# Moving the memory-key projections from the cross-attention phase into the tail of the mixer phase, with new buffer homes for the memory operands and keys

A Trainium2 kernel in Tile, reviewed for correctness before it was run.

## The reference

~~~python
import math
import jax
import jax.numpy as jnp
from jax import lax
import numpy as np
D_MODEL = 1024
BATCH = 1
SEQ = 512
DEPTH = 2
MEM_LEN = 256
SB_HEADS = 8
SB_HEAD_DIM = 64
SB_WIDTH = SB_HEADS * SB_HEAD_DIM
SB_BLOCK = 128
GDN_HEADS = 4
GDN_HEAD_DIM = 128
GDN_WIDTH = GDN_HEADS * GDN_HEAD_DIM
GDN_CHUNK = 64
CONV_WIDTH = 4
MIX_WIDTH = SB_WIDTH + GDN_WIDTH
OFF_SB = 3 * SB_WIDTH
OFF_GQKV = OFF_SB + 3 * GDN_WIDTH
OFF_GZ = OFF_GQKV + GDN_WIDTH
OFF_GA = OFF_GZ + GDN_HEADS
N_IN = OFF_GA + GDN_HEADS
XATTN_HEADS = 4
XATTN_HEAD_DIM = D_MODEL // XATTN_HEADS
D_FF = 2816
RMS_EPS = 1e-6
L2_EPS = 1e-6
kernel_name = "hymba_sb_gdn_macaron_memory_trunk"
F32 = jnp.float32
def rms_norm(x, gain, eps=RMS_EPS):
    xf = x.astype(F32)
    y = xf * lax.rsqrt(jnp.mean(xf * xf, axis=-1, keepdims=True) + eps)
    return (y * gain.astype(F32)).astype(x.dtype)
def l2_normalize(x, eps=L2_EPS):
    xf = x.astype(F32)
    return xf * lax.rsqrt(jnp.sum(xf * xf, axis=-1, keepdims=True) + eps)
def swiglu_ffn(x, w_in, w_out):
    gate, up = jnp.split(x @ w_in, 2, axis=-1)
    return (jax.nn.silu(gate) * up) @ w_out
def stick_breaking_attention(q, k, v):
    B, H, S, Dh = q.shape
    scale = Dh ** -0.5
    outs = []
    for blk in range(S // SB_BLOCK):
        q0 = blk * SB_BLOCK
        q1 = q0 + SB_BLOCK
        qb = q[:, :, q0:q1]
        kb = k[:, :, :q1]
        vb = v[:, :, :q1]
        z = jnp.einsum('bhtd,bhsd->bhts', qb, kb, preferred_element_type=F32) * scale
        t_idx = q0 + jnp.arange(SB_BLOCK)[:, None]
        s_idx = jnp.arange(q1)[None, :]
        causal = s_idx < t_idx
        log_beta = jax.nn.log_sigmoid(z)
        log_1m_beta = jnp.where(causal, log_beta - z, 0.0)
        between = lax.cumsum(log_1m_beta, axis=3, reverse=True) - log_1m_beta
        a = jnp.where(causal, jnp.exp(log_beta + between), 0.0)
        outs.append(jnp.einsum('bhts,bhsd->bhtd', a.astype(v.dtype), vb))
    return jnp.concatenate(outs, axis=2)
def causal_depthwise_conv(x, w):
    K, C = w.shape
    return lax.conv_general_dilated(
        x, w[:, None, :].astype(x.dtype), window_strides=(1,), padding=[(K - 1, 0)],
        dimension_numbers=('NWC', 'WIO', 'NWC'), feature_group_count=C)
def gated_delta_rule(q, k, v, g, beta):
    B, H, S, Dk = q.shape
    Dv = v.shape[-1]
    C = GDN_CHUNK
    N = S // C
    q = q * (Dk ** -0.5)
    def chunks(t):
        return t.reshape(B, H, N, C, *t.shape[3:])
    q, k, v, g, beta = chunks(q), chunks(k), chunks(v), chunks(g), chunks(beta)
    g = jnp.cumsum(g, axis=-1)
    tril_incl = jnp.tril(jnp.ones((C, C), dtype=bool))
    strict = jnp.tril(jnp.ones((C, C), dtype=bool), -1)
    diff = g[..., :, None] - g[..., None, :]
    decay = jnp.where(tril_incl, jnp.exp(jnp.where(tril_incl, diff, 0.0)), 0.0)
    kbeta = k * beta[..., None]
    lower = jnp.where(strict, jnp.einsum('bhnck,bhnek->bhnce', kbeta, k) * decay, 0.0)
    eye = jnp.eye(C, dtype=F32)
    rhs = jnp.concatenate([v * beta[..., None], kbeta * jnp.exp(g)[..., None]], axis=-1)
    sol = lax.linalg.triangular_solve(lower + eye, rhs, left_side=True, lower=True)
    u = sol[..., :Dv]
    w = sol[..., Dv:]
    qk = jnp.where(tril_incl, jnp.einsum('bhnck,bhnek->bhnce', q, k) * decay, 0.0)
    q_dec = q * jnp.exp(g)[..., None]
    g_last = g[..., -1]
    k_to_end = k * jnp.exp(g_last[..., None] - g)[..., None]
    def step(state, xs):
        q_i, qk_i, u_i, w_i, gl_i, kend_i = xs
        v_new = u_i - jnp.einsum('bhck,bhkv->bhcv', w_i, state)
        o_i = (jnp.einsum('bhck,bhkv->bhcv', q_i, state)
               + jnp.einsum('bhce,bhev->bhcv', qk_i, v_new))
        state = (state * jnp.exp(gl_i)[..., None, None]
                 + jnp.einsum('bhck,bhcv->bhkv', kend_i, v_new))
        return state, o_i
    xs = tuple(jnp.moveaxis(t, 2, 0) for t in (q_dec, qk, u, w, g_last, k_to_end))
    state0 = jnp.zeros((B, H, Dk, Dv), F32)
    _, o = lax.scan(step, state0, xs)
    return jnp.moveaxis(o, 0, 2).reshape(B, H, S, Dv)
def hybrid_mixer(xn, w_in, conv_w, a_log, dt_bias, sb_out_norm, gdn_out_norm, w_out):
    B, S, _ = xn.shape
    proj = xn @ w_in
    sb_qkv, gdn_qkv, gdn_z, gdn_a, gdn_b = jnp.split(
        proj, [OFF_SB, OFF_GQKV, OFF_GZ, OFF_GA], axis=-1)
    def to_heads(t, h, d):
        return t.reshape(B, S, h, d).transpose(0, 2, 1, 3)
    sq, sk, sv = (to_heads(t, SB_HEADS, SB_HEAD_DIM) for t in jnp.split(sb_qkv, 3, axis=-1))
    sb = stick_breaking_attention(sq, sk, sv)
    sb = rms_norm(sb, sb_out_norm.reshape(SB_HEADS, 1, SB_HEAD_DIM))
    sb = sb.transpose(0, 2, 1, 3).reshape(B, S, SB_WIDTH)
    gdn_qkv = jax.nn.silu(causal_depthwise_conv(gdn_qkv, conv_w))
    gq, gk, gv = (to_heads(t, GDN_HEADS, GDN_HEAD_DIM) for t in jnp.split(gdn_qkv, 3, axis=-1))
    gq, gk = l2_normalize(gq), l2_normalize(gk)
    beta = jax.nn.sigmoid(gdn_b.astype(F32)).transpose(0, 2, 1)
    g = (-jnp.exp(a_log.astype(F32))
         * jax.nn.softplus(gdn_a.astype(F32) + dt_bias.astype(F32))).transpose(0, 2, 1)
    go = gated_delta_rule(gq, gk, gv.astype(F32), g, beta)
    go = go.transpose(0, 2, 1, 3)
    go = rms_norm(go, gdn_out_norm) * jax.nn.silu(
        gdn_z.reshape(B, S, GDN_HEADS, GDN_HEAD_DIM).astype(F32))
    go = go.reshape(B, S, GDN_WIDTH).astype(xn.dtype)
    return jnp.concatenate([sb, go], axis=-1) @ w_out
def memory_cross_attention(xn, memn, w_q, w_kv, w_o):
    B, S, D = xn.shape
    M = memn.shape[1]
    q = (xn @ w_q).reshape(B, S, XATTN_HEADS, XATTN_HEAD_DIM)
    k, v = jnp.split(memn @ w_kv, 2, axis=-1)
    k = k.reshape(B, M, XATTN_HEADS, XATTN_HEAD_DIM)
    v = v.reshape(B, M, XATTN_HEADS, XATTN_HEAD_DIM)
    s = jnp.einsum('bshd,bmhd->bhsm', q, k, preferred_element_type=F32) * (XATTN_HEAD_DIM ** -0.5)
    p = jax.nn.softmax(s, axis=-1).astype(v.dtype)
    o = jnp.einsum('bhsm,bmhd->bshd', p, v).reshape(B, S, D)
    return o @ w_o
def setup_inputs(seed: int = 0) -> dict:
    key = jax.random.key(seed)
    ks = jax.random.split(key, 24)
    L, D = DEPTH, D_MODEL
    def normal(k, shape, scale):
        return jax.random.normal(k, shape, F32) * scale
    def gain(k, shape):
        return 1.0 + 0.02 * jax.random.normal(k, shape, F32)
    dt = jnp.exp(jax.random.uniform(ks[9], (L, GDN_HEADS), F32, math.log(1e-3), math.log(1e-1)))
    return {
        "x": normal(ks[0], (BATCH, SEQ, D), 1.0),
        "mem": normal(ks[1], (BATCH, MEM_LEN, D), 1.0),
        "ffn1_norm": gain(ks[2], (L, D)),
        "ffn1_w_in": normal(ks[3], (L, D, 2 * D_FF), D ** -0.5),
        "ffn1_w_out": normal(ks[4], (L, D_FF, D), D_FF ** -0.5),
        "mix_norm": gain(ks[5], (L, D)),
        "w_in": normal(ks[6], (L, D, N_IN), D ** -0.5),
        "conv_w": normal(ks[7], (L, CONV_WIDTH, 3 * GDN_WIDTH), CONV_WIDTH ** -0.5),
        "a_log": jnp.log(jax.random.uniform(ks[8], (L, GDN_HEADS), F32, 1.0, 16.0)),
        "dt_bias": dt + jnp.log(-jnp.expm1(-dt)),
        "sb_out_norm": gain(ks[10], (L, SB_WIDTH)),
        "gdn_out_norm": gain(ks[11], (L, GDN_HEAD_DIM)),
        "w_out": normal(ks[12], (L, MIX_WIDTH, D), MIX_WIDTH ** -0.5),
        "xattn_norm": gain(ks[13], (L, D)),
        "mem_norm": gain(ks[14], (L, D)),
        "xattn_w_q": normal(ks[15], (L, D, D), D ** -0.5),
        "xattn_w_kv": normal(ks[16], (L, D, 2 * D), D ** -0.5),
        "xattn_w_o": normal(ks[17], (L, D, D), D ** -0.5),
        "ffn2_norm": gain(ks[18], (L, D)),
        "ffn2_w_in": normal(ks[19], (L, D, 2 * D_FF), D ** -0.5),
        "ffn2_w_out": normal(ks[20], (L, D_FF, D), D_FF ** -0.5),
        "final_norm": gain(ks[21], (D,)),
    }
def reference(x, mem, ffn1_norm, ffn1_w_in, ffn1_w_out, mix_norm, w_in, conv_w, a_log, dt_bias,
              sb_out_norm, gdn_out_norm, w_out, xattn_norm, mem_norm, xattn_w_q, xattn_w_kv,
              xattn_w_o, ffn2_norm, ffn2_w_in, ffn2_w_out, final_norm):
    h = x
    for l in range(DEPTH):
        h = h + 0.5 * swiglu_ffn(rms_norm(h, ffn1_norm[l]), ffn1_w_in[l], ffn1_w_out[l])
        h = h + hybrid_mixer(rms_norm(h, mix_norm[l]), w_in[l], conv_w[l], a_log[l], dt_bias[l],
                             sb_out_norm[l], gdn_out_norm[l], w_out[l])
        h = h + memory_cross_attention(rms_norm(h, xattn_norm[l]), rms_norm(mem, mem_norm[l]),
                                       xattn_w_q[l], xattn_w_kv[l], xattn_w_o[l])
        h = h + 0.5 * swiglu_ffn(rms_norm(h, ffn2_norm[l]), ffn2_w_in[l], ffn2_w_out[l])
    return rms_norm(h, final_norm)
_drawn_inputs = setup_inputs
def setup_inputs(seed=0):
    import zlib
    import numpy as np
    out = dict(_drawn_inputs(seed))
    spreads = {}
    factors = {'ffn1_norm': 4.309,
     'sb_out_norm': 3.773,
     'gdn_out_norm': 6.051,
     'xattn_norm': 8.0,
     'mem_norm': 8.0,
     'ffn2_norm': 6.569,
     'final_norm': 2.732}
    for name, (base, spread) in spreads.items():
        noise = np.random.default_rng([zlib.crc32(name.encode()), seed]).standard_normal(out[name].shape)
        drawn = base * np.exp(spread * noise) if base else spread * noise
        out[name] = jnp.asarray(drawn.astype(out[name].dtype))
    for name, factor in factors.items():
        out[name] = (out[name] * factor).astype(out[name].dtype)
    return out
~~~

## The kernel before

This version passed the check below.

Parts that the change does not touch are left out, as marked.

~~~python
import concourse.bass as bass
import concourse.tile as tile
from concourse import mybir
F32 = mybir.dt.float32
F32R = mybir.dt.float32r
BF16 = mybir.dt.bfloat16
I32 = mybir.dt.int32
AF = mybir.ActivationFunctionType
ALU = mybir.AluOpType
PSUM = bass.MemoryType.PSUM
P = 128
D = 1024
S = 512
M = 256
DEPTH = 2
KD = D // P
NT = S // P
NF = 22
FGROUPS = ((0, 8), (8, 16), (16, 22))
SBH = 8
W_BUFS = 4
GH = 4
XH = 4
EPS = 1e-6
NEG = -1e30
LEVELS = (1, 2, 4, 8, 16, 32, 64)
BLK = 32
C_ID, C_TRI, C_ONE, C_BD, C_LV = (i * P for i in range(5))
C_BI = C_LV + len(LEVELS) * P
C_BO = C_BI + BLK
C_END = C_BO + 2
G_F1, G_MX, G_XA, G_ME, G_F2, G_SB, G_GD, G_CV, G_AL, G_DT, G_LAYER = (
    0, 8, 16, 24, 32, 40, 44, 45, 93, 97, 101)
G_END = DEPTH * G_LAYER + 8
class Trunk:
# ... lines 36 to 48 left out
    def sb(self, shape, tag, dt=F32, bufs=1):
        return self.pool.tile(shape, dt, tag=tag, name=self.name(tag), bufs=bufs)
    def slot(self, tag, dt=F32, shape=(P, S)):
        return self.sb(list(shape), tag, dt)
    def turn(self, key, names):
        i = self.rot.get(key, 0)
        self.rot[key] = i + 1
        return names[i % len(names)]
    def bank(self, key, names, shape=(P, S)):
        tag = self.turn(key, names)
        return self.ppool.tile(list(shape), F32, tag=tag, name=self.name(tag), bufs=1)
    def mark(self, name, lat=0.0):
        self.ev[name] = self.clk + lat
    def weave(self, *threads):
        ready = {t: 0.0 for t in threads}
        while ready:
# ... lines 65 to 87 left out
    def setup(self):
# ... lines 89 to 98 left out
        first = [self.wpool.tile([P, KD * P], F32, tag="wraw", name=self.name("wraw"), bufs=3) for _ in range(2)]
# ... lines 100 to 126 left out
        nc.vector.memset(self.cv[:, 0:4], 0.0)
    def gain(self, layer, off, k=0):
        o = layer * G_LAYER + off + k
        return self.gn[:, o:o + 1]
    def split_act(self, hi, src, scale=None):
        if scale is None:
            self.nc.scalar.copy(hi, src)
# ... lines 134 to 137 left out
    def load(self, src):
        raw = self.wpool.tile([P, KD * P], F32, tag="wraw", name=self.name("wraw"), bufs=3)
# ... lines 140 to 145 left out
    def unit(self, raw):
        n = raw.shape[1]
        hi = self.wpool.tile([P, KD * P], F32R, tag="whi", name=self.name("whi"), bufs=W_BUFS)
        lo = self.wpool.tile([P, KD * P], F32R, tag="wlo", name=self.name("wlo"), bufs=W_BUFS)
# ... lines 150 to 152 left out
    PIECES = {0: 2, 2: 4, 4: 8}
    def piece(self, k):
        return slice(k * P, self.PIECES[k] * P)
    def first(self, k):
        cs = self.piece(k)
        for i, raw in enumerate(self.loaded):
            if k == 0:
                self.ahead.append(tuple(self.wpool.tile([P, KD * P], F32R, tag=t, name=self.name(t), bufs=W_BUFS)
# ... lines 161 to 171 left out
    def part(self, *srcs):
        n = sum(t.shape[1] for t in srcs)
        hi = self.wpool.tile([P, KD * P], F32R, tag="whi", name=self.name("whi"), bufs=W_BUFS)[:, :n]
        lo = self.wpool.tile([P, KD * P], F32R, tag="wlo", name=self.name("wlo"), bufs=W_BUFS)[:, :n]
# ... lines 176 to 182 left out
    def mm3(self, out, l, r, start, stop, skip=False):
        self.mm(out, l[0], r[0], start=start, stop=False, skip_group_check=skip)
        self.mm(out, l[0], r[1], start=False, stop=False, skip_group_check=skip)
        self.mm(out, l[1], r[0], start=False, stop=stop, skip_group_check=skip)
    def products(self, count, x, banks, n=S, kn=None, apart=False):
        us = [self.take() for _ in range(count)]
        ps = [self.bank("dense", banks) for _ in range(count)]
# ... lines 190 to 224 left out
    def rows(self, bank, cols, nt=NT):
        for t in range(nt):
            self.mm(bank[:, t * P:(t + 1) * P], cols[:, t:t + 1].to_broadcast([P, P]),
                                  self.ident, start=t == 0, stop=True, skip_group_check=t > 0)
    def to_x(self, k, src, scale=None):
        hi, lo = self.slot(f"xh{k}", F32R), self.slot(f"xl{k}", F32R)
        self.split_act(hi, src, scale)
# ... lines 232 to 236 left out
        return hi, lo
    def squares(self, k, slots, cols=slice(0, S), add=True):
        nc = self.nc
        h = self.h[k][:, cols]
# ... lines 241 to 249 left out
    def norm(self, layer, off, sq_slots):
# ... lines 251 to 258 left out
        return x
    def rms_columns(self, banks, cols=slice(0, S), last=None):
        nt = (cols.stop - cols.start) // P
        b = self.bank("rms", banks)
# ... lines 263 to 268 left out
        return self.rsqrt(ms, nt, "rn") if last is None else self.rsqrt_log(ms, nt, "rn")
    def rms(self, banks, *waits):
        yield waits[0]
        self.rt = self.rms_columns(banks)
# ... lines 273 to 277 left out
        self.mark("rb")
    def rms_rows(self, banks, *waits):
        yield waits[0]
        b = self.bank("rms", banks)
# ... lines 282 to 289 left out
    WHOLE = 5
    G_SLOTS = [*(f"s{i}" for i in range(20, 27)), *(f"x{c}{i}" for c in "hl" for i in range(KD))]
    X_SLOTS = [f"s{i}" for i in (35, 36, 37, 39, *range(12, 20))]
    @classmethod
    def ffn_plan(cls, w_in, w_out):
        r = []
        for i, (f0, f1) in enumerate(FGROUPS):
# ... lines 297 to 300 left out
    SQ = ("s0", "s1", "s34")
    def ffn(self, layer, off, *beside, out=None):
# ... lines 303 to 305 left out
        if out is not None:
            beside = (self.final(out),)
        self.weave(self.rms(("b6", "b7"), *waits), *beside, self.ffn_parts(layer, off),
                   self.ffn_dense(x, out is not None))
    def ffn_parts(self, layer, off):
# ... lines 311 to 317 left out
        parts = {n: [] for n in ("b11", "b21", "b22", "t1", "t2", "t3", "t4")}
        def split(raw, *names, room=room):
            h, l = room.pop(), room.pop()
            self.split_act(h, raw)
# ... lines 322 to 346 left out
    def ffn_dense(self, x, last):
# ... lines 348 to 352 left out
        def gate_up(f):
# ... lines 354 to 360 left out
            gated(f, ps)
        def gated(f, ps):
            gt = self.slot(self.turn("gt", ("s2", "s3")))
            tt(gt, ps[0], self.rb, op=ALU.mult)
# ... lines 365 to 376 left out
        def fetch(f):
            raw[f] = [self.load(src) for src in self.plan.pop(0)]
        def early(f):
            (a11, a12), (a21, a22) = [(r[:, :half], r[:, half:]) for r in raw[f]]
            w[f] = {}
# ... lines 382 to 440 left out
        def period(f, before, more):
# ... lines 442 to 456 left out
            if self.plan and isinstance(self.plan[0], tuple):
                fetch(f + 2)
        def add(d, p, cols=slice(0, S)):
            h = self.h[d][:, cols]
            stt(out=h, in0=p, scalar=0.5, in1=h, op0=ALU.mult, op1=ALU.add)
# ... lines 462 to 525 left out
    HALVES = (slice(0, S // 2), slice(S // 2, S))
    def final(self, out):
# ... lines 528 to 563 left out
        scaled(1)
    def project_out(self, x, early, free, rest):
        pend = []
        for d in range(0, KD, 2):
# ... lines 568 to 587 left out
    @staticmethod
    def until(*marks):
        if marks:
            yield marks
    MM = ("b0", "b1")
    AT = ("b2", "b3", "b4")
    AV = ("b5",)
    GD = ("b6", "b7")
    IDLE = 12
    def project(self, x, n=S, banks=MM):
        return (yield from self.products(1, x, banks, n))[0]
    def transposes(self, bank, src, n=NT):
# ... lines 600 to 604 left out
    def gates(self, layer):
# ... lines 606 to 640 left out
        yield 7200.0
        b = self.bank("gd", self.GD)
        gf = g.rearrange("p t h -> p (t h)")
        self.mm(b[:, 0:16], self.tri, gf, start=True, stop=True)
# ... lines 645 to 657 left out
    def sb_project(self, pair, x):
        nc = self.nc
        t4 = self.sb([P, 4, S], "qk", F32R, bufs=2)
        kk, qq = [t4[:, i, :] for i in range(2)], [t4[:, 2 + i, :] for i in range(2)]
        ql = self.ql[pair % 2]
        half = [slice(64 * i, 64 * i + 64) for i in range(2)]
        for j in range(2):
            ps = yield from self.project(x)
            tmp = self.slot("s12")
            nc.vector.scalar_tensor_tensor(out=tmp, in0=ps, scalar=0.125 if j == 0 else 1.0, in1=self.rb,
                                           op0=ALU.mult, op1=ALU.mult)
# ... lines 669 to 674 left out
        if pair:
            yield (f"vt{pair - 1}",)
        ps = yield from self.project(x)
        self.vf = self.slot("s14")
        nc.vector.tensor_tensor(self.vf, ps, self.rb, op=ALU.mult)
        self.qk[pair] = kk, qq, ql
        self.mark(f"sbp{pair}", 2600.0)
    SBQ = (((3, 0, 512),), ((2, 0, 384), (0, 384, 128)), ((1, 0, 256),))
    SBK = ((0, 0), (1, 0), (2, 0), (1, 384))
    def sb_pair(self, layer, pair):
# ... lines 685 to 695 left out
        self.mark(f"vt{pair}")
        kk, qq, ql = self.qk[pair]
        raw, aa = {}, {}
        def scores(j, n):
            bl = self.SBQ[n]
            z = self.bank("at", self.AT)
            w = sum(b[2] for b in bl)
            for i, (t, c, width) in enumerate(bl):
                mm(z[:, c + width - P:c + width], self.nsb, self.idb, start=i == 0, stop=False, skip_group_check=True)
                ts = slice(t * P, (t + 1) * P)
                mm(z[:, c:c + width], qq[j][:, ts], kk[j][:, :width], start=False, stop=False, skip_group_check=True)
                mm(z[:, c:c + width], ql[j][:, ts], kk[j][:, :width], start=False, stop=True, skip_group_check=True)
                yield 600.0
            t1 = raw[n] = self.slot(self.turn("t1", t1s))[:, :w]
            nc.scalar.activation(t1, z[:, :w], AF.Abs)
            nc.scalar.activation(t1, t1, AF.Exp, scale=-1.0)
            nc.scalar.activation(t1, t1, AF.Ln, bias=1.0)
            nc.vector.scalar_tensor_tensor(out=t1, in0=z[:, :w], scalar=0.0, in1=t1,
                                           op0=ALU.max, op1=ALU.add)
            run = self.slot(self.turn("run", ("s19", "s20", "s21")))
            for t, c, width in bl:
                back = slice(c + width - 1, c - 1 if c else None, -1)
                nc.vector.tensor_tensor_scan(out=run[:, back], data0=self.ones[:, 0:1].to_broadcast([P, width]),
                                             data1=t1[:, back], initial=0.0, op0=ALU.mult, op1=ALU.add)
            nc.vector.tensor_tensor(t1, z[:, :w], run[:, :w], op=ALU.subtract)
            nc.scalar.activation(t1, t1, AF.Exp)
        def turned(n, at):
            for t, c, width in self.SBQ[n]:
                for s in range(t + 1):
# ... lines 725 to 727 left out
        def weights(n, at):
            w = sum(b[2] for b in self.SBQ[n])
            if w <= S // 2:
                one = self.slot(self.turn("sbs", names), F32R)
                hi, lo = one[:, :w], one[:, w:2 * w]
            else:
                hi, lo = (self.slot(self.turn("sbs", names), F32R)[:, :w] for _ in range(2))
            self.split_act(hi, at[n][:, :w])
            self.split_low(lo, at[n][:, :w], hi)
            aa[n] = hi, lo
        def values(j, s, av):
            n, c = self.SBK[s]
            cs = slice(c, c + S - s * P)
            v = vv[:, s, 2 * j:2 * j + 2, :].rearrange("p a d -> p (a d)")
            for i in range(2):
                mm(av[:, s * P:], v, aa[n][i][:, cs], start=s + i == 0, stop=True, skip_group_check=True)
        for n in range(3):
            yield from scores(0, n)
            yield 0
        o = self.slot(("s0", "s1", "s13", "s37")[pair])
        for j in range(2):
            yield 11000.0
            at = [self.bank("at", self.AT) for _ in range(3)]
            for n in range(3):
                turned(n, at)
            for n in range(3):
                weights(n, at)
            yield 2500.0
            av = self.bank("av", self.AV)
            for s in range(NT):
                if j == 0 and s < 3:
                    yield from scores(1, s)
                    if s == 2:
                        self.mark(f"qk{pair}")
                values(j, s, av)
                yield 500.0 if s < 3 else 0
            own, other = slice(64 * j, 64 * j + 64), slice(64 - 64 * j, P - 64 * j)
            low = self.slot(self.turn("t1", t1s))
            nc.scalar.copy(low[own], av[other])
            nc.vector.tensor_tensor(o[own], av[own], low[own], op=ALU.add)
        sq = self.slot(self.turn("t1", t1s))
        nc.scalar.activation(sq, o, AF.Square)
        yield 4900.0
# ... lines 771 to 775 left out
        r = self.rsqrt_log(ms, 8, "sn")
        wide = self.slot(self.turn("t1", t1s))
        nc.vector.tensor_copy(wide.rearrange("p (c d) -> p c d", d=64),
                              r.unsqueeze(2).to_broadcast([P, 8, 64]))
        yield 4700.0
        b = self.bank("av", self.AV)
        self.transposes(b, wide)
        nc.vector.scalar_tensor_tensor(out=o, in0=o, scalar=self.gain(layer, G_SB, pair), in1=b,
                                       op0=ALU.mult, op1=ALU.mult)
        self.sbo[pair] = o
        self.mark(f"sb{pair}", 17600.0)
    def gdn_project(self, layer, head, x, ready=()):
        nc = self.nc
        qkv = self.sb([P, 3, S], "qkv", bufs=2)
        for j in range(3):
            ps = ready[j] if j < len(ready) else (yield from self.project(x))
            cv = self.cv
            nc.vector.tensor_tensor(cv[:, 4:4 + S], ps, self.rb, op=ALU.mult)
            y = qkv[:, j, :]
            w = [self.gain(layer, G_CV, (4 * j + head) * 4 + i) for i in range(4)]
            nc.scalar.activation(y, cv[:, 1:1 + S], AF.Copy, scale=w[0])
            for i in range(1, 4):
                nc.vector.scalar_tensor_tensor(out=y, in0=cv[:, 1 + i:1 + i + S], scalar=w[i], in1=y,
                                               op0=ALU.mult, op1=ALU.add)
        last = nc.scalar.activation(qkv, qkv, AF.Silu)
        self.exp_set(last)
        self.qkv[head] = [qkv[:, j, :] for j in range(3)]
        self.mark(f"gdp{head}", 11100.0)
    def after(self, i):
# ... lines 805 to 808 left out
    def gdn_head(self, layer, head):
# ... lines 810 to 813 left out
        yield (f"gdp{head}",)
        q, k, v = self.qkv[head]
        gt = self.gt
        col = lambda t: t[:, :, head]
# ... lines 818 to 820 left out
        ch = lambda t, c: t[:, c * P:(c + 1) * P]
        gd = lambda: self.bank("gd", self.GD)
        def each(b, l, r):
            for c in range(NT):
# ... lines 825 to 828 left out
        for c in range(NT):
            mm(ch(bg, c), gt["g"][:, c, head:head + 1].to_broadcast([P, P]), self.tri,
               start=c == 0, stop=True, skip_group_check=c > 0)
        junk = self.slot("s34")
        ss = self.sb([P, NT], "ss", bufs=2)
        for c in range(NT):
# ... lines 835 to 857 left out
        yield 2600.0
        lt, qt, vt = self.slot("s34"), self.slot("s35"), self.slot("s32")
        b2 = [gd(), gd()]
        for c in range(NT):
# ... lines 862 to 866 left out
        XR = x4[:, 0:2, :].rearrange("p a (c j d) -> p (a c) j d", j=2, d=BLK)
# ... lines 868 to 876 left out
        for g in range(P // BLK):
            r = slice(g * BLK, (g + 1) * BLK)
            nc.vector.tensor_copy(XR[r, :, 1, :], v3(lt)[r, :, r])
        U = self.slot("s39")
# ... lines 881 to 906 left out
        X, Y = self.slot("s36"), self.slot("s18")
# ... lines 908 to 926 left out
        nc.vector.tensor_scalar(out=rho, in0=rho, scalar1=P ** -0.5, scalar2=None, op0=ALU.mult)
        o = self.slot("s39")
        st = None
        for c in range(NT):
# ... lines 931 to 941 left out
            y = self.sb([P, P], "yv", bufs=2)
            nc.vector.tensor_copy(y, b[:, :P])
            yield 800.0
            s2 = None
            if c < NT - 1:
                bs = gd()
                mm(bs[:, :P], ch(kend, c), y, start=True, stop=True)
                s2 = self.sb([P, P], "st", bufs=2)
                if st is None:
                    nc.vector.tensor_copy(s2, bs[:, :P])
                else:
                    stt(out=s2, in0=st, scalar=gt["egl"][:, c, head:head + 1], in1=bs[:, :P],
                        op0=ALU.mult, op1=ALU.add)
            bo = gd()
            mm(bo[:, :P], ch(qt, c), y, start=True, stop=st is None)
            if st is not None:
                mm(bo[:, :P], ch(qd, c), st, start=False, stop=True)
            nc.scalar.copy(ch(o, c), bo[:, :P])
            st = s2
            yield 1000.0
        self.mark(f"q{head}")
        mo = self.sb([P, NT], "mo", bufs=2)
        junk = self.slot("s18")
        for c in range(NT):
            nc.scalar.activation(ch(junk, c), ch(o, c), AF.Square, accum_out=mo[:, c:c + 1])
        tt(mo, mo, rho, op=ALU.mult)
        tt(mo, mo, rho, op=ALU.mult)
        nc.vector.tensor_scalar(out=mo, in0=mo, scalar1=1.0 / P, scalar2=EPS, op0=ALU.mult, op1=ALU.add)
        ro = self.rsqrt_log(mo, NT, "ro")
        tt(ro, ro, rho, op=ALU.mult)
        on = self.on[head] = self.slot(f"s{4 + head}")
        tt(v3(on), v3(o), wide(ro), op=ALU.mult)
        self.mark(f"g{head}", 5400.0)
    @staticmethod
    def mixer_plan(wi, wo):
        r = []
        for p in range(4):
            r += [wi[12 + 4 * j + p] for j in range(3)] + [wi[4 * j + p] for j in range(3)]
        return r + [wi[24 + p] for p in range(4)] + [wo[d] for d in range(KD)]
    def mixer(self, layer):
        nc = self.nc
        self.begin()
        x = self.norm(layer, G_MX, ("s15", "s16", "s17"))
        self.ql = [[self.slot(n, F32R) for n in names] for names in (("s13", "s37"), ("s2", "s3"))]
        for pair in self.ql:
            for i, t in enumerate(pair):
                self.nc.gpsimd.memset(t[64 * (1 - i):64 * (2 - i)].bitcast(F32), 0.0)
        self.sbo, self.on, self.qkv, self.qk = {}, {}, {}, {}
        gdn = self.mixer_gdn(layer)
        self.urgent = (gdn,)
        self.weave(self.rms(self.GD, 9000.0, 4000.0), gdn, self.mixer_sb(layer), self.mixer_dense(layer, x))
    def mixer_gdn(self, layer):
        yield ("ab",)
        yield from self.gates(layer)
        for p in range(4):
            yield from self.gdn_head(layer, p)
    def mixer_sb(self, layer):
        for p in range(4):
            yield from self.sb_pair(layer, p)
    def gate_weights(self, layer):
        raw = self.slot("s36")[:, :KD * 8]
        self.nc.sync.dma_start(raw, self.a["wg"][layer])
        wg = self.slot("s35", F32R)[:, :KD * 16].rearrange("p (k c) -> p k c", c=16)
        raw = raw.rearrange("p (k c) -> p k c", c=8)
        self.split_act(wg[:, :, 0:8], raw)
        self.split_low(wg[:, :, 8:16], raw, wg[:, :, 0:8])
        return wg
    def mixer_dense(self, layer, x):
        nc = self.nc
        wg = self.gate_weights(layer)
        early = yield from self.products(1, x, self.AT[:1])
        b = self.bank("dense", self.AT[1:2])
        for k, (xh, xl) in enumerate(x):
            parts = [(b[:16, :], wg[:, k, :], xh), (b[:8, :], wg[:, k, 0:8], xl)]
            for i, (o, l, r) in enumerate(parts if k == 0 else parts[::-1]):
                self.mm(o, l, r, start=k + i == 0, stop=True, skip_group_check=k + i > 0)
            yield 200.0
        self.ab16 = self.slot("s14", shape=(16, S))
        nc.scalar.copy(self.ab16, b[:16, :])
        early.append((yield from self.project(x)))
        yield ("rb",)
        self.mark("ab")
        for p in range(4):
            if p >= 2:
                yield (f"q{p - 2}",)
            yield from self.gdn_project(layer, p, x, early if p == 0 else [])
            if p >= 2:
                yield (f"qk{p - 2}",)
            yield from self.sb_project(p, x)
        yield ("qk2",)
        z = self.sb([P, 4, S], "qk", bufs=2)
        for p in range(4):
            ps = yield from self.project(x)
            nc.vector.tensor_tensor(z[:, p, :], ps, self.rb, op=ALU.mult)
        last = nc.scalar.activation(z, z, AF.Silu)
        self.exp_set(last)
        ops = []
        def turned(p):
            yield (f"sb{p}",)
            ops.append(self.to_x(p, self.sbo[p]))
        def gated():
            for p in range(4):
                yield (f"g{p}",)
                b = self.bank("gate", ("b4", "b5"))
                self.transposes(b, self.on[p])
                t = self.slot(self.turn("gz", ("s12", "s2")))
                nc.vector.scalar_tensor_tensor(out=t, in0=b, scalar=self.gain(layer, G_GD),
                                               in1=z[:, p, :], op0=ALU.mult, op1=ALU.mult)
                ops.append(self.to_x(4 + p, t))
        yield from self.project_out(ops, [turned(p) for p in range(4)], "sb3", gated())
    def mem_norm(self):
        nc = self.nc
        yield ("last",)
        acc = self.cv[:, 4:]
        for i in range(4):
            t = self.slot(("s33", "s6")[i % 2])
            nc.sync.dma_start(t.rearrange("p (k m) -> p k m", k=2), self.a["memT"][:, 2 * i:2 * i + 2, :])
            dst = t if i else acc
            nc.scalar.activation(dst, t, AF.Square)
            if i:
                nc.vector.tensor_tensor(acc, acc, t, op=ALU.add)
            yield 2000.0
        nc.vector.tensor_tensor(acc[:, :M], acc[:, :M], acc[:, M:], op=ALU.add)
        yield 6000.0
        b = self.bank("rms", self.GD)
        self.col_sums(b, acc, self.ones[:, 0:1], 1, nt=2)
        ms = self.sb([P, 2], "mms")
        nc.vector.tensor_scalar(out=ms, in0=b[:, :2], scalar1=1.0 / D, scalar2=EPS,
                                op0=ALU.mult, op1=ALU.add)
        mt = self.mt = self.rsqrt(ms, 2, "mn")
        yield 7000.0
        b = self.bank("rms", self.GD)
        self.rows(b, mt, nt=2)
        self.mb = self.sb([P, M], "mb")
        nc.scalar.copy(self.mb, b[:, :M])
    def load_mem(self):
        mem = self.sb([P, 4, S], "qk", bufs=2)
        for i in range(4):
            self.nc.sync.dma_start(mem[:, i, :].rearrange("p (k m) -> p k m", k=2),
                                     self.a["memT"][:, 2 * i:2 * i + 2, :])
        return mem
    def mem_operands(self, layer):
        nc = self.nc
        mem = self.load_mem()
        x = []
        for k in range(KD):
            if k % 2 == 0:
                mh, ml = self.slot(f"s{k // 2}", F32R), self.slot(f"s{4 + k // 2}", F32R)
            cs = slice((k % 2) * M, (k % 2 + 1) * M)
            g = self.gain(layer, G_ME, k)
            nc.scalar.activation(mh[:, cs], mem[:, k // 2, cs], AF.Copy, scale=g)
            nc.vector.scalar_tensor_tensor(out=ml[:, cs], in0=mem[:, k // 2, cs], scalar=g,
                                           in1=mh[:, cs].bitcast(F32), op0=ALU.mult, op1=ALU.subtract)
            x.append((mh[:, cs], ml[:, cs]))
        return x
    @staticmethod
    def xattn_plan(wq, wkv, wo):
        wv = [wkv[KD + 4 * h:KD + 4 * h + 4, :, 2 * P * i:2 * P * (i + 1)].rearrange("i p c -> p i c")
              for h in range(2) for i in range(KD // 2)]
        return [*(wkv[i] for i in range(KD)), *wv, *(wq[i] for i in range(KD)), *(wo[i] for i in range(KD))]
    def xattn(self, layer):
        self.begin()
        mem = self.mem_operands(layer)
        x = self.norm(layer, G_XA, ("s24", "s25", "s26"))
        self.kt, self.vm, self.q, self.xo = {}, {}, {}, []
        self.weave(self.rms(self.GD, 8000.0, 9000.0), self.xattn_heads(), self.xattn_dense(mem, x))
    def xattn_dense(self, mem, x):
        nc = self.nc
        kv4 = self.sb([P, 4, S], "qk", bufs=2)
        room = [self.slot(f"s{i}") for i in (34, 35, 36)] + [kv4[:, i, :] for i in range(4)] + [self.slot("s39")]
        for i in range(KD):
            if i % 2 == 0:
                kt = self.kt[i // 2] = room[i // 2]
            ps = yield from self.project(mem, M, self.MM + self.AT[:2])
            nc.vector.tensor_tensor(kt[:, (i % 2) * M:(i % 2 + 1) * M], ps[:, :M], self.mb, op=ALU.mult)
        for h in range(2):
            ps = [self.bank("dense", self.MM + self.AT[:2]) for _ in range(2)]
            for i in range(KD // 2):
                hi, lo = (t.rearrange("p (i c) -> p i c", i=4) for t in self.take())
                for k in (2 * i, 2 * i + 1):
                    cs = slice((k % 2) * P, (k % 2 + 1) * P)
                    for m, p in enumerate(ps):
                        ms = slice(m * P, (m + 1) * P)
                        self.mm3(p.rearrange("p (i c) -> p i c", i=4), (mem[k][0][:, ms], mem[k][1][:, ms]),
                                 (hi[:, :, cs], lo[:, :, cs]), k == 0, k == KD - 1)
                    yield 0
                self.held -= 1
            for j in range(2):
                vm = self.vm[2 * h + j] = room[4 + 2 * h + j]
                for m, p in enumerate(ps):
                    nc.scalar.activation(vm[:, m * M:(m + 1) * M], p[:, j * M:(j + 1) * M], AF.Copy,
                                         scale=self.mt[:, m:m + 1])
        for i in range(KD):
            if i >= 4 and i % 2 == 0:
                yield (f"sc{i // 2 - 2}",)
            ps = yield from self.project(x, banks=(("b0", "b7", "b1")[i % 3],))
            j = i % 4
            qh, ql = self.slot(f"s{16 + 2 * j}", F32R), self.slot(f"s{17 + 2 * j}", F32R)
            self.split_act(qh, ps)
            self.split_low(ql, ps, qh)
            self.q[i] = (qh, ql)
            if i % 2:
                self.mark(f"q{i // 2}", 2800.0)
        early = [self.until(*([f"o{k // 2}"] if k % 2 == 0 else [])) for k in range(KD - 2)]
        yield from self.project_out(self.xo, early, "sc3", self.until("o3"))
    def xattn_heads(self):
        nc = self.nc
        tt = nc.vector.tensor_tensor
        for hd in range(XH):
            yield ("rb", f"q{hd}")
            if hd == 0:
                sc = self.sb([P, NT], "xsc")
                nc.vector.tensor_scalar(out=sc, in0=self.rt, scalar1=M ** -0.5, scalar2=None, op0=ALU.mult)
            q = [self.q[2 * hd], self.q[2 * hd + 1]]
            kk = self.kt[hd].rearrange("p (n m) -> p n m", n=2)
            vv = self.vm[hd].rearrange("p (m d) -> p m d", m=2)
            kv = self.sb([P, 3, 2, M], "qkv", F32R, bufs=2)
            kh, kl, vh = (kv[:, i] for i in range(3))
            vl = self.sb([P, 2, M], "vl", F32R)
            self.split_act(kh, kk)
            self.split_low(kl, kk, kh)
            self.split_act(vh, vv)
            self.split_low(vl, vv, vh)
            yield 1500.0 if hd == 0 else 0
            es = []
            for half in range(2):
                b = self.bank("xs", ("b2", "b3"))
                for i in range(2):
                    t = slice((2 * half + i) * P, (2 * half + i + 1) * P)
                    for n in range(2):
                        self.mm3(b[:, i * M:(i + 1) * M], (q[n][0][:, t], q[n][1][:, t]),
# ... lines 1173 to 1175 left out
                nc.vector.tensor_reduce(out=mx, in_=b3, axis=mybir.AxisListType.X, op=ALU.max)
                s2 = sc[:, 2 * half:2 * half + 2]
                nc.vector.scalar_tensor_tensor(out=mx, in0=mx, scalar=-1.0, in1=s2,
                                               op0=ALU.mult, op1=ALU.mult)
                e = self.slot(self.turn("xe", ("s24", "s25")), shape=(P, 2, M))
                sm = self.sb([P, 2], "xsm", bufs=2)
                for i in range(2):
                    nc.scalar.activation(e[:, i, :], b3[:, i, :], AF.Exp, bias=mx[:, i:i + 1],
                                         scale=s2[:, i:i + 1], accum_out=sm[:, i:i + 1])
                nc.vector.reciprocal(sm, sm)
                tt(e, e, sm.unsqueeze(2).to_broadcast([P, 2, M]), op=ALU.mult)
                es.append(e)
                yield 0
            self.mark(f"sc{hd}")
# ... lines 1190 to 1198 left out
            for m in range(2):
                ph, pl = (self.slot(("s26", "s31", "s32", "s33")[2 * m + i], F32R) for i in range(2))
                self.split_act(ph, pt[m])
                self.split_low(pl, pt[m], ph)
                pp.append((ph, pl))
            yield 1200.0
            for i in range(2):
                ps = self.bank("xo", self.GD[:1])
                for m in range(2):
                    d = slice(i * P, (i + 1) * P)
                    self.mm3(ps, (vh[:, m, d], vl[:, m, d]), pp[m], m == 0, m == 1)
                j = 2 * (2 * hd + i)
                if 8 <= j < 12:
                    if j == 8:
                        o4 = self.sb([P, 4, S], "qk", F32R, bufs=2)
                    oh, ol = o4[:, j - 8, :], o4[:, j - 7, :]
                else:
                    oh, ol = self.slot(f"s{j}", F32R), self.slot(f"s{j + 1}", F32R)
                self.split_act(oh, ps)
                self.split_low(ol, ps, oh)
                self.xo.append((oh, ol))
                if i == 0:
                    yield 1800.0
            self.mark(f"o{hd}", 1300.0)
def blocks(w):
    import numpy as np
    k, n = w.shape
# ... lines 1226 to 1229 left out
def constants():
# ... lines 1231 to 1233 left out
    for b in LEVELS:
        parts.append((i // (2 * b) == j // (2 * b)) & (i // b > j // b))
    parts.append(i % BLK == j[:, :BLK])
    parts.append(i // (P // 2) == j[:, :2])
    rparts = [-1.0 * (i >= j), NEG * (i >= j), NEG * (i > j)]
    return [np.concatenate([np.asarray(p, np.float32) for p in q], axis=1) for q in (parts, rparts)]
def pack(inputs):
    import numpy as np
    a = {n: np.asarray(v) for n, v in inputs.items()}
    L = range(DEPTH)
    out = dict(zip(("cst", "csr"), constants()))
    out["xT"] = np.ascontiguousarray(a["x"][0].T.reshape(KD, P, S).transpose(1, 0, 2))
    out["memT"] = np.ascontiguousarray(a["mem"][0].T.reshape(KD, P, M).transpose(1, 0, 2))
    g = []
    for l in L:
        for n in ("ffn1_norm", "mix_norm", "xattn_norm", "mem_norm", "ffn2_norm", "sb_out_norm",
                  "gdn_out_norm"):
            g.append(columns(a[n][l]))
        g.append(a["conv_w"][l].reshape(4, 12, P).transpose(2, 1, 0).reshape(P, 48))
        g.append(np.broadcast_to(a["a_log"][l], (P, GH)))
        g.append(np.broadcast_to(a["dt_bias"][l], (P, GH)))
    g.append(columns(a["final_norm"]))
    out["gn"] = np.ascontiguousarray(np.concatenate(g, axis=1))
    for i in (1, 2):
        w = [blocks(a[f"ffn{i}_w_in"][l]) for l in L]
        out[f"f{i}i"] = np.stack([b.reshape(2, NF, P, D).transpose(1, 0, 2, 3) for b in w])
        out[f"f{i}o"] = np.stack([blocks(a[f"ffn{i}_w_out"][l]) for l in L])
    split = 28 * P
    out["wi"] = np.stack([blocks(a["w_in"][l][:, :split]) for l in L])
    out["wg"] = np.ascontiguousarray(
        a["w_in"][:, :, split:].reshape(DEPTH, KD, P, 8).transpose(0, 2, 1, 3).reshape(DEPTH, P, KD * 8))
    for n, k in (("wo", "w_out"), ("xq", "xattn_w_q"), ("xkv", "xattn_w_kv"), ("xo", "xattn_w_o")):
        out[n] = np.stack([blocks(a[k][l]) for l in L])
    return out
def body(tc, a, out, steps=None):
    with tc.tile_pool(name="sb", bufs=1) as pool, tc.tile_pool(name="w", bufs=1) as wpool, \
            tc.tile_pool(name="ps", bufs=1, space=PSUM) as ppool, \
            tc.manual_schedule(engines={mybir.EngineType.PE}):
        t = Trunk((pool, wpool, ppool), tc, a)
        if steps is not None:
            return steps(t, out)
        for l in range(DEPTH):
            t.plan += t.ffn_plan(a["f1i"][l], a["f1o"][l])
            t.plan += t.mixer_plan(a["wi"][l], a["wo"][l])
            t.plan += t.xattn_plan(a["xq"][l], a["xkv"][l], a["xo"][l])
            t.plan += t.ffn_plan(a["f2i"][l], a["f2o"][l])
        t.setup()
        for l in range(DEPTH):
            t.ffn(l, G_F1, *([] if l else [t.mem_norm()]))
            t.mixer(l)
            t.xattn(l)
            t.ffn(l, G_F2, out=out if l == DEPTH - 1 else None)
def kernel(**inputs):
    import numpy as np
    import concourse.bacc as bacc
    from concourse.bass_utils import run_bass_kernel_spmd
    arrays = {n: np.ascontiguousarray(v) for n, v in pack(inputs).items()}
    nc = bacc.Bacc("TRN2", target_bir_lowering=False, num_devices=1)
    a = {n: nc.dram_tensor(n, v.shape, mybir.dt.from_np(v.dtype), kind="ExternalInput").ap()
         for n, v in arrays.items()}
    out = nc.dram_tensor("outT", (P, KD, S), F32, kind="ExternalOutput").ap()
    with tile.TileContext(nc) as tc:
        body(tc, a, out)
    r = run_bass_kernel_spmd(nc, [arrays], core_ids=[0])
    y = np.asarray(r.results[0]["outT"])
    return np.ascontiguousarray(y.transpose(2, 1, 0).reshape(1, S, D))
~~~

## The change

The mixer's dense thread has spare TensorE time while the last stick-breaking pair and the last delta-rule head finish. The change runs the eight memory-key blocks there. It loads `memT` two K-blocks at a time through the idle `cv` buffer during the z projections and keeps the hi/lo memory operands in `qkv`, `vl`, `ml`, `s12`, `s14` and `qk` storage. Keys land in `s0`, `s13`, `s34` and `s35`, the weight plan is reordered to match, and cross-attention starts directly with the value projections on the same operands.

~~~diff
--- before.py
+++ after.py
@@ -971,14 +971,15 @@
         tt(ro, ro, rho, op=ALU.mult)
         on = self.on[head] = self.slot(f"s{4 + head}")
         tt(v3(on), v3(o), wide(ro), op=ALU.mult)
         self.mark(f"g{head}", 5400.0)
-    @staticmethod
-    def mixer_plan(wi, wo):
+    KEYS = 8
+    @classmethod
+    def mixer_plan(cls, wi, wo, wkv):
         r = []
         for p in range(4):
             r += [wi[12 + 4 * j + p] for j in range(3)] + [wi[4 * j + p] for j in range(3)]
-        return r + [wi[24 + p] for p in range(4)] + [wo[d] for d in range(KD)]
+        return r + [wi[24 + p] for p in range(4)] + [wkv[i] for i in range(cls.KEYS)] + [wo[d] for d in range(KD)]
     def mixer(self, layer):
         nc = self.nc
         self.begin()
         x = self.norm(layer, G_MX, ("s15", "s16", "s17"))
@@ -1028,12 +1029,14 @@
             if p >= 2:
                 yield (f"qk{p - 2}",)
             yield from self.sb_project(p, x)
         yield ("qk2",)
+        self.load_mem(0)
         z = self.sb([P, 4, S], "qk", bufs=2)
         for p in range(4):
             ps = yield from self.project(x)
             nc.vector.tensor_tensor(z[:, p, :], ps, self.rb, op=ALU.mult)
+            self.mem_operands(layer, p)
         last = nc.scalar.activation(z, z, AF.Silu)
         self.exp_set(last)
         ops = []
         def turned(p):
@@ -1043,13 +1046,18 @@
             for p in range(4):
                 yield (f"g{p}",)
                 b = self.bank("gate", ("b4", "b5"))
                 self.transposes(b, self.on[p])
-                t = self.slot(self.turn("gz", ("s12", "s2")))
+                t = self.slot(self.turn("gz", ("s2", "s3")))
                 nc.vector.scalar_tensor_tensor(out=t, in0=b, scalar=self.gain(layer, G_GD),
                                                in1=z[:, p, :], op0=ALU.mult, op1=ALU.mult)
                 ops.append(self.to_x(4 + p, t))
-        yield from self.project_out(ops, [turned(p) for p in range(4)], "sb3", gated())
+        for p in range(3):
+            yield from turned(p)
+        self.kt = {}
+        yield from self.keys(range(self.KEYS), self.MM)
+        early = [self.until()] * 3 + [turned(3)]
+        yield from self.project_out(ops, early, "sb3", gated())
     def mem_norm(self):
         nc = self.nc
         yield ("last",)
         acc = self.cv[:, 4:]
@@ -1073,48 +1081,52 @@
         b = self.bank("rms", self.GD)
         self.rows(b, mt, nt=2)
         self.mb = self.sb([P, M], "mb")
         nc.scalar.copy(self.mb, b[:, :M])
-    def load_mem(self):
-        mem = self.sb([P, 4, S], "qk", bufs=2)
-        for i in range(4):
-            self.nc.sync.dma_start(mem[:, i, :].rearrange("p (k m) -> p k m", k=2),
-                                     self.a["memT"][:, 2 * i:2 * i + 2, :])
-        return mem
-    def mem_operands(self, layer):
-        nc = self.nc
-        mem = self.load_mem()
-        x = []
-        for k in range(KD):
-            if k % 2 == 0:
-                mh, ml = self.slot(f"s{k // 2}", F32R), self.slot(f"s{4 + k // 2}", F32R)
-            cs = slice((k % 2) * M, (k % 2 + 1) * M)
-            g = self.gain(layer, G_ME, k)
-            nc.scalar.activation(mh[:, cs], mem[:, k // 2, cs], AF.Copy, scale=g)
-            nc.vector.scalar_tensor_tensor(out=ml[:, cs], in0=mem[:, k // 2, cs], scalar=g,
+    def load_mem(self, i):
+        self.nc.sync.dma_start(self.cv[:, 4:].rearrange("p (k m) -> p k m", k=2),
+                               self.a["memT"][:, 2 * i:2 * i + 2, :])
+    def mem_operands(self, layer, i):
+        nc = self.nc
+        if i == 0:
+            t = self.sb([P, 3, S], "qkv", F32R, bufs=2)
+            self.mem = []
+            self.mem_room = [t[:, 0, :], t[:, 1, :], t[:, 2, :], self.sb([P, S], "vl", F32R),
+                             self.sb([P, S], "ml", F32R), self.slot("s12", F32R), self.slot("s14", F32R)]
+        if i == 3:
+            self.mem_room.append(self.sb([P, 4, S], "qk", F32R, bufs=2)[:, 0, :])
+        raw = self.cv[:, 4:]
+        mh, ml = self.mem_room[2 * i:2 * i + 2]
+        for j in range(2):
+            cs = slice(j * M, (j + 1) * M)
+            g = self.gain(layer, G_ME, 2 * i + j)
+            nc.scalar.activation(mh[:, cs], raw[:, cs], AF.Copy, scale=g)
+            nc.vector.scalar_tensor_tensor(out=ml[:, cs], in0=raw[:, cs], scalar=g,
                                            in1=mh[:, cs].bitcast(F32), op0=ALU.mult, op1=ALU.subtract)
-            x.append((mh[:, cs], ml[:, cs]))
-        return x
-    @staticmethod
-    def xattn_plan(wq, wkv, wo):
+            self.mem.append((mh[:, cs], ml[:, cs]))
+        if i < 3:
+            self.load_mem(i + 1)
+    def keys(self, blocks, banks):
+        for i in blocks:
+            if i % 2 == 0:
+                self.kt[i // 2] = self.slot(("s0", "s13", "s34", "s35")[i // 2])
+            ps = yield from self.project(self.mem, M, banks)
+            self.nc.vector.tensor_tensor(self.kt[i // 2][:, (i % 2) * M:(i % 2 + 1) * M], ps[:, :M], self.mb,
+                                         op=ALU.mult)
+    @classmethod
+    def xattn_plan(cls, wq, wkv, wo):
         wv = [wkv[KD + 4 * h:KD + 4 * h + 4, :, 2 * P * i:2 * P * (i + 1)].rearrange("i p c -> p i c")
               for h in range(2) for i in range(KD // 2)]
-        return [*(wkv[i] for i in range(KD)), *wv, *(wq[i] for i in range(KD)), *(wo[i] for i in range(KD))]
+        return [*(wkv[i] for i in range(cls.KEYS, KD)), *wv, *(wq[i] for i in range(KD)), *(wo[i] for i in range(KD))]
     def xattn(self, layer):
         self.begin()
-        mem = self.mem_operands(layer)
         x = self.norm(layer, G_XA, ("s24", "s25", "s26"))
-        self.kt, self.vm, self.q, self.xo = {}, {}, {}, []
-        self.weave(self.rms(self.GD, 8000.0, 9000.0), self.xattn_heads(), self.xattn_dense(mem, x))
+        self.vm, self.q, self.xo = {}, {}, []
+        self.weave(self.rms(self.GD, 8000.0, 9000.0), self.xattn_heads(), self.xattn_dense(self.mem, x))
     def xattn_dense(self, mem, x):
         nc = self.nc
         kv4 = self.sb([P, 4, S], "qk", bufs=2)
-        room = [self.slot(f"s{i}") for i in (34, 35, 36)] + [kv4[:, i, :] for i in range(4)] + [self.slot("s39")]
-        for i in range(KD):
-            if i % 2 == 0:
-                kt = self.kt[i // 2] = room[i // 2]
-            ps = yield from self.project(mem, M, self.MM + self.AT[:2])
-            nc.vector.tensor_tensor(kt[:, (i % 2) * M:(i % 2 + 1) * M], ps[:, :M], self.mb, op=ALU.mult)
+        yield from self.keys(range(self.KEYS, KD), self.MM + self.AT[:2])
         for h in range(2):
             ps = [self.bank("dense", self.MM + self.AT[:2]) for _ in range(2)]
             for i in range(KD // 2):
                 hi, lo = (t.rearrange("p (i c) -> p i c", i=4) for t in self.take())
@@ -1126,9 +1138,9 @@
                                  (hi[:, :, cs], lo[:, :, cs]), k == 0, k == KD - 1)
                     yield 0
                 self.held -= 1
             for j in range(2):
-                vm = self.vm[2 * h + j] = room[4 + 2 * h + j]
+                vm = self.vm[2 * h + j] = kv4[:, 2 * h + j, :]
                 for m, p in enumerate(ps):
                     nc.scalar.activation(vm[:, m * M:(m + 1) * M], p[:, j * M:(j + 1) * M], AF.Copy,
                                          scale=self.mt[:, m:m + 1])
         for i in range(KD):
@@ -1273,9 +1285,9 @@
         if steps is not None:
             return steps(t, out)
         for l in range(DEPTH):
             t.plan += t.ffn_plan(a["f1i"][l], a["f1o"][l])
-            t.plan += t.mixer_plan(a["wi"][l], a["wo"][l])
+            t.plan += t.mixer_plan(a["wi"][l], a["wo"][l], a["xkv"][l])
             t.plan += t.xattn_plan(a["xq"][l], a["xkv"][l], a["xo"][l])
             t.plan += t.ffn_plan(a["f2i"][l], a["f2o"][l])
         t.setup()
         for l in range(DEPTH):
~~~

## The check

The check is the build for the chip, then a run in the instruction-level simulator with its race detector on. The run must end, and the outputs must be finite and agree with the reference within bounds. The ways it can end:

A. it passes
B. a data race: two accesses to the same memory (SBUF, PSUM or DRAM) that nothing orders, a PSUM bank conflict among them
C. a semaphore race: a wait that different increments can meet, or an increment or clear that is not ordered with a wait and can change what the wait sees
D. deadlock or hang: instructions wait on each other for ever, whether the build finds the cycle, the simulator stops, or the run times out
E. NaN or inf turns up in an output or on the way
F. wrong values: finite, but they differ from the reference by more than the check allows
G. a read of memory that was never written or still holds another tile's data, or an access out of bounds
H. the build refuses the kernel: no space, an operand or instruction that the hardware rules do not allow, or a check of the builder such as low-precision accumulation
I. the chip stops the program with an error

## The review, before the run

**Weight order.** `mixer_plan` now yields 24 projection blocks, 4 z, 8 `wkv`, 8 `wo`. The dense thread consumes exactly that: projections, z, `keys(range(self.KEYS, ...))`'s mixer counterpart `keys(range(self.KEYS), self.MM)`, then `project_out`. With `KEYS = 8` both `wkv[i] for i in range(cls.KEYS, KD)` and the second `keys` call are empty. Safe.

**cv staging.** `load_mem(0)` is traced after `gdn_project(3)`, the last convolution reader. Each `load_mem(i + 1)` follows the reads of block i. One thread issues them all, and access tracking orders the DMA against its readers. The zero prefix `cv[:, 0:4]` is untouched. `cv[:, 4:]` holds 512 columns, so the two-by-256 view fits.

**Indices and numerics.** Gain `2 * i + j` matches memory block 2i+j. `self.mem` receives eight pairs in order. The arithmetic, `self.mb` and `self.mt` are unchanged. Only written columns of the `qk` tile are read.

**Cross-attention reuse.**
- `kt[0]` in `s0` is read by head 0 before that head writes `xo` there.
- `kt[1]` in `s13` and the operands in `s12`/`s14` are dead before head 3 writes those slots.
- `vl` and `qkv` are rewritten only after `q0`, which follows the value projections.
- `kv4` takes z's `qk` slot and `o4` takes the memory slot.

**Small points.** `[self.until()] * 3` repeats one generator; once exhausted it returns at once. `turned(0..2)` runs before `keys`, so `s0` and `s13` are free. `gz` moves to `s2`/`s3`, which held `ql[1]`; `gated` follows `sb3`, so pair 3 has finished with them. Banks b0/b1 are disjoint from AT, AV and GD.

**Space.** `ml` is a new 2 KiB tag; `vl` keeps its size. The SBUF page gives about 208 KiB usable per partition. The visible tags come close to that, so a refusal is possible but not shown.

**Where order rests on timing.** PE order is the traced order (`manual_schedule`). A PE read of a new tile must not be traced before the old tile's last PE read, or, if no other slot can come free, the slot wait closes a cycle. These three places have no mark of their own:

1. `qkv` for memory blocks 0 and 1 (the hi half) reuses a delta-rule head's slot, expected to be head 2's, without `q2`. The first PE reader is `keys`, after `sb2` plus 17600 ns, when head 2 should be finished.

2. The `qk` tile at `i == 3` reuses pair 3's slot without `qk3`. From the start of pair 3 the yields give about 2400 + 11000 + 2500 + 2800 = 18700 ns before the last scores matmuls, plus several microseconds of matmul time and contention. `keys` reaches k=6 about 2 µs after it starts. If only `sb2` + 17600 held it back, the order would be nearly level, perhaps reversed. Normally the z loop also stands in between: 4 × 24 matmuls of 512 columns, about 20 µs of PE time after `sb_project(3)`, shared with the urgent delta-rule thread. Where dense work paces pair 3, k=6 comes near 30 µs against roughly 23 to 25 µs.

3. `kt[2]`/`kt[3]` take `s34`/`s35`, which head 3 uses for `lt` and `qt`. If key blocks 4 and 6 were traced before head 3 first wrote those, `kt` would hold the slots into cross-attention and the build would stall. Four or more 2.6 µs key blocks precede them, and head 3 starts before pair 3, so head 3 should be past that point. For `kt[3]`, `project_out` reuses b0 only after all eight blocks, when `q3` should have been traced.

The place least worthy of trust is item 2, with item 3 next. Both depend on balance between threads rather than on a `yield`. The balance of dense work against the stick-breaking chain appears to keep them in order.

Chances: A 52%, B 1%, C 1%, D 33%, E 1%, F 2%, G 3%, H 6%, I 1%.

Forecast: A

## The result

The version deadlocked.

~~~text
DeadlockException: Deadlock detected!
Tile qk_1182_6327 (needed by I-6329, InstTensorScalarPtr from kernel.py::1103) is waiting for a slot of tag 'qk' of pool 'sb' (bufs=2); all of that tag's slots are held by qk_1028_5635, qk_1092_5923.
Tile whi_1207_6439 (needed by I-6441, InstTensorCopy from kernel.py::133) is waiting for a slot of tag 'whi' of pool 'w' (bufs=4); all of that tag's slots are held by whi_1134_6067, whi_1158_6189, whi_1166_6242, whi_1191_6349.
Tile wraw_1233_6594 (needed by I-6595, InstDMACopy from kernel.py::144) is waiting for a slot of tag 'wraw' of pool 'w' (bufs=3); all of that tag's slots are held by wraw_1206_6437, wraw_1214_6486, wraw_1222_6542.
If the tiles on a line above must be live at the same time, raise bufs= for their tag or give some of them another tag.
  line 1307, in kernel: with tile.TileContext(nc) as tc:
~~~

## The repair

A later version passed the same check. Against the failing version:

~~~diff
--- before.py
+++ after.py
@@ -1029,18 +1029,20 @@
             if p >= 2:
                 yield (f"qk{p - 2}",)
             yield from self.sb_project(p, x)
         yield ("qk2",)
         self.load_mem(0)
         z = self.sb([P, 4, S], "qk", bufs=2)
         for p in range(4):
             ps = yield from self.project(x)
             nc.vector.tensor_tensor(z[:, p, :], ps, self.rb, op=ALU.mult)
+            if p == 3:
+                yield ("qk3",)
             self.mem_operands(layer, p)
         last = nc.scalar.activation(z, z, AF.Silu)
         self.exp_set(last)
         ops = []
         def turned(p):
             yield (f"sb{p}",)
             ops.append(self.to_x(p, self.sbo[p]))
         def gated():
             for p in range(4):
~~~

## Why

**The waiter.** In the failing version, line 1103, counted from the hunk header `@@ -1073,48 +1081,52 @@`, is the `scalar_tensor_tensor` in `mem_operands` that writes `ml`. Only the call with `i == 3` makes a `qk` tile: `self.mem_room.append(self.sb([P, 4, S], "qk", F32R, bufs=2)[:, 0, :])`. In that call `ml` is `mem_room[7]`, the new tile. Tiles and instructions appear to share one counter: tile 6327, then the activation, then I-6329. On that reading I-6329 is the first trip, `j == 0`.

**The holders.** In code order the mixer's `qk` tiles are the four `t4` of `sb_project`, then `z`, then the memory tile. There are two slots, and tiles of one tag are first written in code order. The holders are therefore pair 3's `t4` and `z`. `z` is needed until `gated` reads `z[:, p, :]`. The memory tile can only take pair 3's slot.

**The cycle.**
- Pair 3's `t4` is freed after its last readers, the TensorE matmuls on `qq[j]` and `kk[j]` in `scores(1, 2)`. The code marks that point with `self.mark(f"qk{pair}")`.
- `manual_schedule(engines={mybir.EngineType.PE})` makes TensorE run in traced order.
- The dense thread waits for `("qk2",)` before the z loop and for `sb0` to `sb2` before `keys`, but not for `qk3`.
- Here `keys` must have been traced before pair 3's last score matmuls. Every key block reads all of `self.mem`, the new `qk` tile included.
- So the key matmul needs I-6329, I-6329 needs pair 3's slot, and that slot needs score matmuls queued on TensorE behind the key matmul.

The `whi` and `wraw` lines follow from this. Split weights stay held because TensorE no longer moves, and raw weights queue behind them. The suggested larger `bufs=` treats a symptom, since the three tiles need not be live together.

**Why the order could tip.** After `mark("sb2", 17600.0)` pair 3 begins. Its printed yields up to the last score matmuls are 2400 + 11000 + 2500 + 600 + 500 + 1200 + 500 = 18700 ns, without matmul time. `keys` may start 17600 ns after the same mark.

The z loop need not separate them. The last mark awaited before it is `qk2`, which is set inside pair 2. After that mark pair 2 still yields 500 + 11000 + 2500 + 1500 + 4900 + 4700 = 25100 ns. By the review's count the z loop needs about 20 µs of TensorE time, which it shares with the other threads.

**The repair.** `if p == 3:` with `yield ("qk3",)` holds the dense thread until pair 3's last score matmuls are traced, before `mem_operands(layer, 3)` makes the tile. TensorE then meets those matmuls first, the slot comes free, the write of `ml` runs and the keys follow. This cures the cycle: it extends to the sixth tile the rule that `qk{p - 2}` and `qk2` already apply. The wait comes after z's last bank is read, so it keeps no PSUM bank busy. Both added lines belong to the fix.

**Not settled.** The scheduler in `weave` and the start of `sb_pair` are left out, so the exact margin by which `keys` overtook is unknown. The `qkv` slot taken without `q2`, and `s34` and `s35`, still have no mark of their own. No waiter on them was listed and the repaired version passed, but the new wait also delays `keys`.

## On a chip

The build refuses this version, so no program reaches the chip. If the same TensorE order and slot wait did reach it, the engines would wait for ever, since the Trainium skill's page on debugging hangs lists an unsatisfiable set of dependencies or semaphore waits as a cause of hangs. This rests on that page and the code; nothing was run on a chip.

## The review in hindsight

The review named the cause. Its item 2 says the `qk` tile at `i == 3` "reuses pair 3's slot without `qk3`", and it found that with `sb2` + 17600 alone the order would be "nearly level, perhaps reversed". It still chose A and gave D 33%.

The step that went wrong was "Normally the z loop also stands in between", followed by "Where dense work paces pair 3, k=6 comes near 30 µs". That counts the z loop's 20 µs from the start of pair 3. For the other case the review had "nearly level, perhaps reversed", but it did not show why that case should be the rarer one.

`mixer_sb` runs the pairs one after another, and the last mark awaited before the z loop is `qk2`, which is set in the middle of pair 2. The printed yields left in pair 2 come to 25100 ns, enough for the z loop to finish before pair 3 starts if it gets most of TensorE. That case leaves 17600 ns plus about 2 µs against 18700 ns plus matmul time, which is no margin to pass on.

The neighbouring lines pointed the same way: each earlier `qk` tile that takes over the slot of another mixer tile waits for the mark of the tile two places before it.

## What to carry to other kernels

When a change adds a tile to a tag with N slots, write out that tag's tiles in code order and find what orders the new tile after the last reader of the tile N places earlier. If an engine runs in a fixed order, the old tile's last read there must be traced before the new tile's first read, or, if no other slot can come free, the slot wait closes a cycle. A time estimate between woven threads does not replace a named wait, least of all where every earlier reuse of the tag has one.
